# A change to a kernel

A Trainium2 kernel in Tile. Each change is traced through the code before it is run; then its result is given, and at the end why.

## The inputs

From the reference program:

~~~python
D_MODEL = 1024
BATCH = 1
SEQ = 256
DEPTH = 1
RET_WIDTH = D_MODEL
RET_HEADS = 8
RET_HEAD_DIM = RET_WIDTH // RET_HEADS
RET_CHUNK = 128
ROPE_BASE = 10000.0
LRU_WIDTH = D_MODEL
LRU_BLOCKS = 8
LRU_BLOCK_DIM = LRU_WIDTH // LRU_BLOCKS
LRU_C = 8.0
CONV_WIDTH = 4
MIX_WIDTH = RET_WIDTH + LRU_WIDTH
IN_SPLITS = (RET_WIDTH, 2 * RET_WIDTH, 3 * RET_WIDTH, 4 * RET_WIDTH, 4 * RET_WIDTH + LRU_WIDTH)
IN_WIDTH = 4 * RET_WIDTH + 2 * LRU_WIDTH
NORM_EPS = 1e-6
D_MIX = D_MODEL
HEAD_DIM = 64
ATTN_WIDTH = D_MIX // 2
CONV_WIDTH_2 = D_MIX // 4
POOL_WIDTH = D_MIX - ATTN_WIDTH - CONV_WIDTH_2
N_ATTN_HEADS = ATTN_WIDTH // HEAD_DIM
POOL_WINDOWS = (2, 4, 8, 16)
N_POOL_GROUPS = len(POOL_WINDOWS)
POOL_GROUP = POOL_WIDTH // N_POOL_GROUPS
CONV_K = 3
MOBA_BLOCK = 256
MOBA_TOP_K = 3
NUM_BUCKETS = 32
MAX_DISTANCE = 1024
D_FF = ((8 * D_MODEL // 3 + 255) // 256) * 256
IN_COLS = 3 * ATTN_WIDTH + 3 * CONV_WIDTH_2 + POOL_WIDTH
DEEPNORM_ALPHA = (2.0 * DEPTH) ** 0.25
def setup_inputs(seed=0):
    out = dict(first_inputs(seed))
    for name, value in second_inputs(seed + 1).items():
        if name != "x":
            out[name + "_2"] = value
    for name, value in third_inputs(seed + 2).items():
        if name != "x":
            out[name + "_3"] = value
    return out
def setup_inputs(seed=0):
    import zlib
    import numpy as np
    out = dict(_drawn_inputs(seed))
    spreads = {}
    factors = {'conv_b': 3.721,
     'gate_a_b': 8.0,
     'gate_x_b': 8.0,
     'mem_norm_3': 8.0,
     'ffn1_norm_3': 5.315,
     'xattn_norm_3': 8.0,
     'ffn2_norm_3': 5.523,
     'rwkv_w1_3': 8.0,
     'rwkv_w2_3': 8.0,
     'rwkv_a0_3': 6.872,
     'rwkv_k_k_3': 8.0,
     'rwkv_k_a_3': 5.341,
     'rwkv_ln_w_3': 6.423,
     'rwkv_ln_b_3': 8.0,
     'gmlp_v_norm_3': 33.467,
     'gmlp_b_s_3': 5.336}
    for name, (base, spread) in spreads.items():
        noise = np.random.default_rng([zlib.crc32(name.encode()), seed]).standard_normal(out[name].shape)
        drawn = base * np.exp(spread * noise) if base else spread * noise
        out[name] = __import__('jax').numpy.asarray(drawn.astype(out[name].dtype))
    for name, factor in factors.items():
        out[name] = (out[name] * factor).astype(out[name].dtype)
    return out
~~~

## The kernel

This version passes the check below. Parts that the changes do not touch are left out, as marked.

~~~python
import math
from contextlib import ExitStack
import numpy as np
import concourse.bass as bass
import concourse.tile as tile
from concourse import mybir
from concourse._compat import with_exitstack
F32 = mybir.dt.float32
R32 = mybir.dt.float32r
F16 = mybir.dt.float16
I32 = mybir.dt.int32
AF = mybir.ActivationFunctionType
ALU = mybir.AluOpType
AX = mybir.AxisListType
P = 128
T = 256
D = 1024
KD = D // P
FF = 2816
KF = FF // P
WB = 2048
# ... lines 22 to 90 left out
def _rwkv_consts():
# ... lines 92 to 99 left out
    parts = [sel, reset] + [level(b) for b in (2, 4, 8, 16)] + [-1.0 * level(1), c32 == r % 32, even, odd]
# ... lines 101 to 109 left out
    for n, key in enumerate(("in_q", "in_k", "in_v", "in_gr", "in_x", "in_gl")):
# ... lines 111 to 131 left out
    w["rw_r"], w["rw_k"], w["rw_v"] = _tiles(a[:, :D]), _tiles(a[:, D:2 * D]), _cols(a[:, 2 * D:])
# ... lines 133 to 155 left out
def arrays_of(i):
# ... lines 157 to 165 left out
    w1, a1, g1, w2, a2, g2 = (i[f"rwkv_{n}_3"][0] for n in ("w1", "a1", "g1", "w2", "a2", "g2"))
# ... lines 167 to 180 left out
        self.parts = parts
# ... lines 182 to 184 left out
class Net:
# ... lines 186 to 188 left out
    WHOLE = ("rw_k", "rw_v")
    def __init__(self, ctx, tc, io, plan):
# ... lines 191 to 201 left out
        self.raw, self.hl, self.cur, self.keep, self.limit, self.rest = {}, {}, [], 0, None, None
        self.pre, self.post, self.raws, self.wait = [], [], 2, False
# ... lines 204 to 206 left out
    def const(self, shape, dt=F32, tag=None):
        n = self.nm(tag or "c")
        return self.pc.tile(shape, dt, tag=n, name=n)
    def slot(self, shape, dt=F32):
        tag = self.free.pop(0)
        t = self.ps_.tile(shape, dt, tag=tag, name=self.nm(tag), bufs=1)
        self.used[id(t)] = (tag, t)
        return t
    def wide(self, kt):
        return Wide([self.slot([P, min(8, kt - k), T], R32) for k in range(0, kt, 8)])
    def drop(self, *ts):
        for t in sum([t.parts if isinstance(t, Wide) else [t] for t in ts], []):
            self.free.append(self.used.pop(id(t))[0])
    def tmp(self, tag, cols=T, dt=F32, bufs=10):
        return self.pt.tile([P, cols] if isinstance(cols, int) else cols, dt, tag=tag, name=self.nm(tag), bufs=bufs)
    def psum(self, tag="d", bufs=4, cols=512):
        return self.pp.tile([P, cols], F32, tag=tag, name=self.nm("ps" + tag), bufs=bufs)
# ... lines 224 to 226 left out
    def act(self, out, in_, func=AF.Identity, **kw):
        return self.nc.scalar.activation(out, in_, func, **kw)
    def stt(self, out, in0, scalar, in1, op0, op1):
        return self.nc.vector.scalar_tensor_tensor(out, in0, scalar, in1, op0=op0, op1=op1)
    def ts(self, out, in0, s1, s2=None, op0=ALU.mult, op1=None):
        if op1 is None:
            return self.nc.vector.tensor_scalar(out, in0, s1, None, op0=op0)
        return self.nc.vector.tensor_scalar(out, in0, s1, s2, op0=op0, op1=op1)
    def split(self, src, hi, lo, g=None, lazy=False):
        def head():
            if g is None:
                self.nc.scalar.copy(hi, src)
            else:
                self.act(hi, src, scale=g)
        def rest():
            if g is None:
                self.nc.vector.tensor_sub(lo, src, hi.bitcast(F32))
            else:
                self.stt(lo, src, g, hi.bitcast(F32), ALU.mult, ALU.subtract)
        if lazy:
            self.chain(head, rest)
        else:
            head()
            rest()
    def soon(self, f):
        self.later(1, f, post=True)
    def chain(self, *fs):
        for i, f in enumerate(fs):
            self.later(i + 1, f)
    def later(self, n, f, post=False):
        (self.post if post else self.pre).append([n, f])
# ... lines 258 to 264 left out
    def tick(self):
        self._run(self.pre)
    def tock(self):
        self._run(self.post)
    def drain(self):
        while self.pre or self.post:
            self.tick()
            self.tock()
    def _dma(self, chunks=1):
        key, j = self.plan[self.dma_i]
        t = self.slot([P, WB])
        n = WB // chunks
        for c in range(chunks):
            self.nc.sync.dma_start(t[:, c * n:(c + 1) * n], self.io["w_" + key][j][:, c * n:(c + 1) * n])
        self.raw[self.dma_i] = t
        self.dma_i += 1
    def _split(self):
# ... lines 282 to 285 left out
        hi, lo = (a[:, s] for a in self.hl[i])
        raw = self.raw[i]
        self._rest()
        self.nc.scalar.copy(hi, raw[:, s])
        def rest():
            self.nc.vector.tensor_sub(lo, raw[:, s], hi.bitcast(F32))
            if part:
                self.drop(self.raw.pop(i))
# ... lines 294 to 296 left out
    def _whole(self):
        i = self.split_i
        while i < min(self.dma_i, self.take_i + self.SPLIT) and self.plan[i][0] in self.WHOLE:
            self.hl[i] = (self.raw.pop(i),)
# ... lines 301 to 306 left out
    def pump(self, split=True):
        n = self.limit or len(self.plan)
        while (self.dma_i < min(n, self.split_i + self.AHEAD)
               and len(self.free) > self.keep + 2 * (self.dma_i >= self.split_i + self.part
                                                  + (1 if self.split_i < self.take_i + 2 else self.raws))):
            self._dma()
        self._whole()
        if not split or self.wait:
            return
        if (self.split_i < min(n, self.take_i + self.SPLIT, self.dma_i) and self.plan[self.split_i][0] not in self.WHOLE
                and (self.part or len(self.free) > self.keep + 1
                     and (self.split_i < self.take_i + 2 or min(n, self.split_i + self.raws) <= self.dma_i))):
            self._split()
        else:
            self._rest()
    def take(self, key, hold=False):
        i = self.take_i
        assert self.plan[i][0] == key, (self.plan[i], key)
        if not hold:
            self.done()
# ... lines 327 to 334 left out
        self.cur.append(self.hl.pop(i))
        return self.cur[-1]
    def done(self):
        for c in self.cur:
            self.drop(*c)
        self.cur = []
    def mul(self, out, a, b, first, last):
        mm = self.nc.tensor.matmul
        if len(a) == 1:
            mm(out, a[0], b[0], start=first, stop=last)
            return
# ... lines 346 to 358 stand in the diff
                    self.mul(ps[m][:, :T], [w[:, s] for w in blocks[b]], [a[:, k] for a in x], k == 0, k == kt - 1)
                if (k + 1) * n0 % 8 == 0:
                    self.pump()
                    self.tick()
                    if k < kt - 1:
                        self.tock()
            for m in range(n0):
                evict(m, ps[m])
            self.tock()
        for m in range(n0, mt):
            ps = self.psum()
            for k in range(kt):
                j = m * kt + k
                if j % 16 == 0:
                    block = self.take(key)
                s = slice((j % 16) * P, (j % 16 + 1) * P)
                self.mul(ps[:, :T], [w[:, s] for w in block], [a[:, k] for a in x], k == 0, k == kt - 1)
                if j % 8 == 7:
                    self.pump()
            if m % extra == extra - 1:
                self.pump()
                if kt > 16:
                    self.pump()
            if m == mt - 1:
                self._rest()
            self.tick()
            evict(m, ps)
            self.tock()
        if drain:
            self.drain()
    def linear_tok(self, key, x, ng, evict, drain=True, every=4, late=False):
        held = []
        for g in range(ng):
            block = self.take(key)
            ps = [self.psum() for _ in range(2)]
            for k in range(KD):
# ... lines 395 to 398 left out
                if k % 4 == 3:
                    self.pump()
                if k % every == every - 1:
                    self.tick()
# ... lines 403 to 405 left out
            if g or not late:
                for e in held:
                    evict(*e)
                held = []
            self.tock()
        if drain:
            self.drain()
    def rsqrt(self, y, v, a):
        self.ts(y.bitcast(I32), v.bitcast(I32), -0.5, 1597463007.0, ALU.mult, ALU.add)
        for _ in range(3):
# ... lines 416 to 418 left out
    def rms_start(self, gname, g0=0, halves=True):
        st = {"g": (gname, g0), "acc": self.tmp("acc", bufs=2), "xh": None}
# ... lines 421 to 423 left out
    def rms_feed(self, st, k, xk, lazy=True):
        if st["xh"] is not None:
            self.split(xk, st["xh"][:, k], st["xl"][:, k], self.col(st["g"][0], st["g"][1] + k), lazy=lazy)
        sq = self.tmp("t") if k else st["acc"]
        def square():
            self.act(sq, xk, AF.Square)
# ... lines 430 to 432 left out
        if lazy:
            self.chain(square, add)
# ... lines 435 to 437 left out
    def rms_stats(self, st, eps=1e-6, at=2):
        r = st["r"] = self.tmp("rB", bufs=2)
        def run():
            ps = self.psum("x")
            self.nc.tensor.matmul(ps[:, :T], self.mean, st["acc"], start=True, stop=True)
            v, a = self.tmp("nv", bufs=1), self.tmp("na", bufs=1)
# ... lines 444 to 451 left out
    def to_cols(self, rB, tag="rc"):
        rc = self.tmp(tag, 2, bufs=2)
        ps = self.psum("x")
        for t in range(2):
            self.nc.tensor.transpose(ps[:, t:t + 1], rB[0:1, t * P:(t + 1) * P], self.ident[0:1, 0:1])
        self.nc.vector.tensor_copy(rc, ps[:, :2])
        return rc
    def setup(self):
        nc, io = self.nc, self.io
        self.x = self.const([P, KD, T], tag="x")
        xf = self.x.rearrange("p k t -> p (k t)")
        self.vecs = self.const([P, NVEC], tag="vecs")
        nc.sync.dma_start(self.vecs, io["vecs"])
        for c in range(2):
            s = slice(c * WB // 2, (c + 1) * WB // 2)
            nc.sync.dma_start(xf[:, s], io["x0"][:, s])
        self._dma(2)
        misc = self.const([P, 256], tag="misc")
# ... lines 470 to 475 stand in the diff
        x = self.x
        st = self.rms_start("norm_in_g")
        xh, xl, acc = st["xh"], st["xl"], st["acc"]
        rope = self.slot([P, 4, T])
# ... lines 480 to 487 stand in the diff
            o = VOFF["lru_lambda"]
            lam = self.vecs[:, o:o + 8]
            self.stt(ab, lam, -1.0, lam, mul, ALU.max)
            self.act(u, ab, AF.Exp, scale=-1.0)
            self.ts(z2, u, 2.0, None, add)
            nc.vector.reciprocal(z2, z2)
            nc.vector.tensor_mul(z, u, z2)
            nc.vector.tensor_mul(z2, z, z)
            self.ts(u, z2, 1.0 / 19)
# ... lines 497 to 504 left out
        for k in range(KD):
            self.split(x[:, k], xh[:, k], xl[:, k], self.col("norm_in_g", k))
# ... lines 507 to 514 left out
        xr = self.slot([P, KD, T])
        xc = self.slot([P, KD, T])
        ra = self.slot([P, KD, T])
        th = self.slot([P, KD, T])
        ix = self.slot([P, KD, T])
        hl = ix
        def ev_x(m, ps):
            nc.vector.tensor_mul(xr[:, m], ps[:, :T], r)
            def last():
                self.act(xc[:, m], xr[:, m], scale=self.col("conv_w", 24 + m), bias=self.col("conv_b", m))
            def taps():
                for j in range(3):
                    d = 3 - j
                    self.stt(xc[:, m, d:], xr[:, m, :T - d], self.col("conv_w", 8 * j + m), xc[:, m, d:], mul, add)
            self.chain(last, taps, lambda: gate(m))
        def gate(n):
            ps = self.psum("x")
            nc.tensor.matmul(ps[:, :T], gates[:, 0, n], xc[:, n], start=True, stop=True)
            nc.tensor.matmul(ps[:, T:], gates[:, 1, n], xc[:, n], start=True, stop=True)
            def acts():
                self.act(ra[:, n], ps[:, :T], AF.Sigmoid, bias=self.col("gate_a_b", n))
                self.act(ix[:, n], ps[:, T:], AF.Sigmoid, bias=self.col("gate_x_b", n))
                self.act(th[:, n], ra[:, n], AF.Tanh, scale=s4[:, n:n + 1])
            self.soon(acts)
            self.later(1, lambda: nc.vector.tensor_mul(ix[:, n], ix[:, n], xc[:, n]))
        self.linear("in_x", (xh, xl), KD, 8, ev_x, drain=False, late=2)
# ... lines 541 to 543 left out
        nc.vector.tensor_mul(sinr, rope[:, 1], r)
        w = self.slot([P, KD, T])
        v = self.slot([P, 2, D])
        def roots():
            self.drop(xr, xc, gates)
            for n in range(8):
                self.act(ra[:, n], ra[:, n], AF.Exp, scale=s8[:, n:n + 1])
            for n in range(8):
                self.act(w[:, n], th[:, n], AF.Sqrt)
        def scan(n):
# ... lines 554 to 560 stand in the diff
            self.later(at, lambda n=n: scan(n))
        def ev_v(g, t, ps):
            self.act(v[:, t, g * 256:(g + 1) * 256], ps[:, :256], scale=rc[:, t:t + 1])
        self.linear_tok("in_v", (xh, xl), 4, ev_v, drain=False)
        q = self.slot([P, KD, T])
        k_ = self.slot([P, KD, T])
        dec = self.slot([P, 8, T])
        nc.sync.dma_start(dec.rearrange("p h t -> p (h t)"), io["decay"])
        def ev_rope(dst):
            def ev(m, ps):
                sw = self.tmp("t")
                nc.scalar.copy(sw[0:64], ps[64:128, :T])
                nc.scalar.copy(sw[64:128], ps[0:64, :T])
                nc.vector.tensor_mul(dst[:, m], ps[:, :T], cosr)
                def rest():
                    nc.vector.tensor_mul(sw, sw, sinr)
                    nc.vector.tensor_add(dst[:, m], dst[:, m], sw)
                self.later(1, rest)
            return ev
        self.keep = 1
        self.linear("in_q", (xh, xl), KD, 8, ev_rope(q), drain=False, late=0)
        orow = self.slot([P, 2, D])
        bst = self.tmp("bst", [P, 16, 6], bufs=1)
        bag = self.tmp("bag", [P, 16, 2], bufs=1)
        gv, gr, ga = (self.tmp(n, 16, bufs=1) for n in ("gv", "gr", "ga"))
        def scores(h):
            pk = self.psum("x")
            nc.tensor.matmul(pk[:, :T], k_[:, h, :P], q[:, h], start=True, stop=True)
            nc.tensor.matmul(pk[:, T:T + P], k_[:, h, P:], q[:, h, P:], start=True, stop=True)
            pt = self.tmp("e", 512, bufs=4)
# ... lines 591 to 593 left out
            self.soon(decay)
            self.later(1, lambda: attend(h, pt))
        def attend(h, pt):
            po = self.psum("x")
# ... lines 598 to 601 left out
            def copy():
                nc.scalar.copy(orow[:, :, h * P:(h + 1) * P], po[:, :T].rearrange("p (t e) -> p t e", t=2))
# ... lines 604 to 608 left out
            self.soon(copy)
# ... lines 610 to 612 left out
        def deviations():
            self.drop(q, k_, v, dec)
# ... lines 615 to 624 left out
        self.keep = 2
        self.linear("in_k", (xh, xl), KD, 8, ev_rope(k_), drain=False, late=0)
        self.keep = 0
        yh, yl = Wide([self.slot([P, KD, T], R32)]), Wide([self.slot([P, KD, T], R32)])
        def gate_out(k, ps, other):
# ... lines 630 to 635 left out
            def out():
                nc.vector.tensor_mul(g, o[0], g)
                self.split(g, yh[:, k], yl[:, k], lazy=True)
            self.chain(silu, out)
        self.later(8, lambda: self.drop(ra, th, w, rope))
        self.linear("in_gl", (xh, xl), KD, 8, lambda m, ps: gate_out(m, ps, lambda: hl[:, m]), drain=False, late=0)
        for y in (yh, yl):
            y.parts.append(self.slot([P, KD, T], R32))
        def turned(m):
            pt = self.psum("x")
            for t in range(2):
                nc.tensor.transpose(pt[:, t * P:(t + 1) * P], orow[:, t, m * P:(m + 1) * P], self.ident)
            return pt[:, :T]
        self.linear("in_gr", (xh, xl), KD, 8, lambda m, ps: gate_out(8 + m, ps, lambda: turned(m)), late=0)
        self.drop(xh, xl, orow, hl)
        st = self.rms_start("norm_out_g")
        self.mem_start()
        self.keep = 4
# ... lines 654 to 662 left out
    def ln_finish(self, st, gname, bname, nxt=None, units=(1, 3, 2)):
# ... lines 664 to 666 left out
        self.keep = 3
        late = self.fill(units[0])
        ps = self.psum("x")
# ... lines 670 to 682 left out
        ps = self.psum("x")
# ... lines 684 to 691 left out
        late = self.fill(units[2])
        ts = {}
# ... lines 694 to 709 left out
        self.drain()
# ... lines 711 to 713 left out
    def mem_start(self):
# ... lines 715 to 719 left out
        def end():
            self.drop(m)
            r = self.rms_stats(st, at=0)
            def copy():
                self.nc.vector.tensor_copy(self.mem_r, r)
                self.nc.vector.tensor_copy(self.mem_rc, self.to_cols(r))
# ... lines 726 to 728 left out
        self.later(8, end, post=True)
        self.mem_dram = self.pd.tile([2, P, WB], F32, name="mem_dram", tag="mem_dram")
        self.fill_n = 0
    def fill(self, n=1):
        out = []
        x = self.mem["xh"], self.mem["xl"]
        for u in range(self.fill_n, self.fill_n + n):
            ps = self.psum()
            if u == 0:
                self.mem_k = self.slot([P, KD, T])
            if u == 8:
                self.mem_v = self.slot([P, 2, D])
            if u % 2 == 0:
                self.mem_w = self.take("mem_k" if u < 8 else "mem_v")
            if u < 8:
                for k in range(KD):
                    s = slice((u % 2 * 8 + k) * P, (u % 2 * 8 + k + 1) * P)
                    self.mul(ps[:, :T], [w[:, s] for w in self.mem_w], [a[:, k] for a in x], k == 0, k == KD - 1)
                out.append(lambda u=u, ps=ps: self.nc.scalar.copy(self.mem_k[:, u], ps[:, :T]))
            else:
                g, t = divmod(u - 8, 2)
                for k in range(KD):
                    s, ts = slice(k * 256, (k + 1) * 256), slice(t * P, (t + 1) * P)
                    self.mul(ps[:, :T], [a[:, k, ts] for a in x], [w[:, s] for w in self.mem_w], k == 0, k == KD - 1)
                out.append(lambda g=g, t=t, ps=ps: self.act(self.mem_v[:, t, g * 256:(g + 1) * 256], ps[:, :T],
                                                            scale=self.mem_rc[:, t:t + 1]))
                if u == 15:
                    self.drop(*x)
            self.pump(split=False)
        self.fill_n += n
        return out
# ... lines 760 to 786 left out
    def block2(self, st):
# ... lines 788 to 790 left out
        bias = self.slot([P, 8, T])
        b = self.bias_dram
        nc.sync.dma_start(bias, bass.AP(tensor=b.tensor, offset=b.offset + 127, ap=[[383, P], [P * 384, 8], [1, T]]))
# ... lines 794 to 811 left out
        self.keep = 0
        S = self.tmp("asum", [P, 8, 2], bufs=1)
        mx = self.tmp("amax", [P, 8, 2], bufs=1)
        def soft(h):
# ... lines 816 to 820 left out
            parts = ((0, slice(0, P)), (1, slice(P, 384)))
# ... lines 822 to 850 left out
        def turned(m):
# ... lines 852 to 854 left out
            hi, lo = mh[:, 2 + m], ml[:, 2 + m]
            self.soon(lambda: nc.scalar.copy(hi, pt[:, :T]))
            self.later(1, lambda: nc.vector.tensor_sub(lo, pt[:, :T], hi.bitcast(F32)))
        self.linear("in2_qk", (xh, xl), KD, 8, ev_qk, drain=False)
# ... lines 859 to 862 left out
        self.linear_tok("in2_v", (xh, xl), 2, ev_v, drain=False)
        def ev_c(m, ps):
            p, i = ps[:, :T], m % 2
            if m < 2:
# ... lines 867 to 882 left out
                def mix():
                    pp = self.psum("x")
                    nc.tensor.matmul(pp[:, :T], pool[:, 2 * T + i * P:2 * T + (i + 1) * P], t, start=True, stop=True)
                    hi, g = mh[:, i], self.col("pool_scale_2", i)
                    self.soon(lambda: self.act(hi, pp[:, :T], scale=g))
                    self.later(1, lambda: self.stt(ml[:, i], pp[:, :T], g, hi.bitcast(F32), mul, ALU.subtract))
# ... lines 889 to 916 left out
        self.keep = 0
# ... lines 918 to 946 left out
    def residual(self, nxt, scale=None, r=None):
# ... lines 948 to 961 left out
        self.keep = 0
# ... lines 963 to 982 left out
    def xattn(self, st, l, nxt):
# ... lines 984 to 991 left out
        def soft(h):
# ... lines 993 to 1008 left out
            def scale():
# ... lines 1010 to 1038 left out
        self.linear(f"xq{l}", (xh, xl), KD, 8, ev, drain=False)
        self.drop(xh, xl)
        nxt = nxt()
        self.keep = 3
        self.linear(f"xo{l}", (oh, ol), KD, 8, self.residual(nxt))
        self.drop(oh, ol, q)
        self.rms_stats(nxt)
        return nxt
    def gmlp(self, st, nxt):
# ... lines 1048 to 1053 left out
        v = [self.slot([P, 2 * D]) for _ in range(2)]
        ss = self.tmp("gss", [P, 2, 8], bufs=1)
        rc = {}
        def ev_v(g, t, ps):
# ... lines 1058 to 1060 left out
            self.act(o, ps[:, :256], AF.Gelu_apprx_tanh, scale=rc[0][:, t:t + 1])
            sq = self.tmp("t")
            self.act(sq, o, AF.Square, accum_out=ss[:, t, g:g + 1])
        self.keep = 4
        self.linear_tok("gm_v", (xh, xl), 8, ev_v, late=True)
        sv, sr, sa = (self.tmp(n, 2, bufs=1) for n in ("sv", "sr", "sa"))
# ... lines 1067 to 1073 left out
        self.keep = 0
        def mix(m, u):
            pv = self.psum("x")
            for c in range(2):
                nc.tensor.matmul(pv[:, c * P:(c + 1) * P], v[c][:, m * P:(m + 1) * P], ws[:, m], start=True, stop=True)
            t = self.tmp("t")
            def out():
                self.stt(t.rearrange("p (c t) -> p c t", c=2), pv[:, :T].rearrange("p (c t) -> p c t", c=2),
                         self.col("gmlp_v_norm_3", m), bs[:, m:m + 1].to_broadcast([P, 2, P]), ALU.mult, ALU.add)
                nc.vector.tensor_mul(t, t, u)
                self.split(t, yh[:, m], yl[:, m], lazy=True)
            self.later(1, out)
        def ev_u(m, ps):
            u = self.tmp("t")
            nc.vector.tensor_mul(u, ps[:, :T], r)
            def gelu():
                self.act(u, u, AF.Gelu_apprx_tanh)
                mix(m, u)
            self.later(1, gelu)
        self.linear("gm_u", (xh, xl), KD, 16, ev_u, late=0)
        self.drop(xh, xl, ws, bs, *v)
        nxt = nxt()
        self.linear("gm_o", (yh, yl), 16, 8, self.residual(nxt))
        self.drop(yh, yl)
        self.rms_stats(nxt)
        return nxt
    def rwkv(self, st, nxt):
        nc, io, x, r = self.nc, self.io, self.x, st["r"]
        mm, mul, add = nc.tensor.matmul, ALU.mult, ALU.add
        flat = lambda a: a.rearrange("p a b -> p (a b)")
        NDEC = math.exp(-0.5)
        self.done()
        cst = self.slot([P, 1218 + 2 * T])
        nc.sync.dma_start(cst[:, :1218], io["rwc"])
        nt = cst[:8, 1218:].rearrange("p (f t) -> p f t", f=2)
# ... lines 1109 to 1113 left out
        wl = [self.slot([P, WB]) for _ in range(3)]
        for t, n in zip(wl, ("lora1", "lora2", "lora3")):
            nc.sync.dma_start(t[:, :io[n].shape[1]], io[n])
        h, dx = self.slot([P, KD, T]), self.slot([P, KD, T])
        parts = lambda key: ([self.slot([P, KD, T])] if key in self.WHOLE else
                             [self.slot([P, KD, T], R32) for _ in range(2)])
        xk = parts("rw_k")
        cols = self.tmp("rwcol", [P, 6, 8], bufs=1)
        vec = lambda n: self.vecs[:, VOFF[n]:VOFF[n] + 8]
        w0h, a0h, kah, kb = (cols[:, i] for i in range(4))
        selr = cols[:, 4:6].rearrange("p a b -> p (a b)").rearrange("p (m f) -> p m f", f=2)
        self.ts(w0h, vec("rwkv_w0_3"), 0.5)
        self.ts(a0h, vec("rwkv_a0_3"), 0.5)
        self.ts(kah, vec("rwkv_k_a_3"), 0.5)
        self.ts(kb, kah, -1.0, 1.0, mul, add)
        for m in range(8):
            self.ts(selr[:, m], sel, self.col("rwkv_r_k_3", m))
        def mix(out, i, k):
            self.stt(out, dx[:, k], self.col("rwkv_mu_3", 8 * i + k), h[:, k], mul, add)
        def mixed(i, k, dst):
# ... lines 1134 to 1191 stand in the diff
                self.act(lt[:, s, P:], psl[s][:, P:288], AF.Tanh, scale=0.5)
                nc.vector.tensor_copy(lt[:, s, 64:P], psl[s][:, 64:P])
                self.ts(lt[:, s, P:], lt[:, s, P:], 0.5, 0.5, mul, add)
            self.later(1, turn)
        def turn():
            pt = [self.psum("x") for _ in range(2)]
            for n, (c, w) in enumerate(((0, P), (P, P), (T, 32))):
                for s in range(2):
                    o = n % 2 * T + s * P
                    nc.tensor.transpose(pt[n // 2][:w, o:o + P], lt[:, s, c:c + w], self.ident)
            def copy():
# ... lines 1203 to 1211 stand in the diff
            if i == m == 0:
                sums.append(self.psum("x"))
            for s in range(2):
                c = i * 32 + s * 16 + 2 * m
                mm(sums[0][:, c:c + 2], t[:, s * P:(s + 1) * P], sl, start=True, stop=True)
        sqs = []
        def ev_k(m, ps):
            if m % 2 == 0:
                sqs.append(self.tmp("e", 512, bufs=4))
            sq = sqs[-1][:, m % 2 * T:m % 2 * T + T]
            nc.scalar.copy(outer(BK, m), q4(ps[:, :T]))
# ... lines 1223 to 1253 stand in the diff
            mm(ps[:, :T], wl[1][:64, s], tw[:64, 0], start=True, stop=True)
# ... lines 1255 to 1264 stand in the diff
                self.act(ta, pa[:, :T], AF.Tanh, scale=0.5, bias=a0h[:, m:m + 1])
                nc.scalar.copy(g[:, m], ps[:, T:])
                self.act(ka, ta, scale=kah[:, m:m + 1], bias=kb[:, m:m + 1])
                self.act(L, L, bias=self.one)
            def scan():
# ... lines 1270 to 1275 stand in the diff
                nc.gpsimd.memset(pe[:, :, 0:1], 1.0)
                self.act(ip, L, AF.Exp, scale=NDEC / 2)
                self.act(pe[:, :, 1:], L.rearrange("p (c s) -> p c s", c=4), AF.Exp, scale=-NDEC / 2)
            def scaled():
                self.stt(ta, ta, 1.0, ip, add, mul)
# ... lines 1281 to 1291 stand in the diff
            if m % 2 == 0:
                G.append(self.slot([P, 4, 4, P]))
# ... lines 1294 to 1300 stand in the diff
                nc.vector.tensor_mul(Gh(2 * m + hd).rearrange("p (a e) c -> p a e c", e=2),
                                     ps.rearrange("p (a e c) -> p a e c", a=2, e=2),
                                     gmask[:, None].to_broadcast([P, 2, 2, P]))
        def by_tokens(m):
            if m % 4 == 0:
                BT.append(self.slot([P, 4, 4, P]))
            bk = BK[m // 4][:, m % 4].rearrange("p c (e q) s -> p (c e) (q s)", e=2)
            t = self.tmp("e", 512, bufs=4)
            nc.vector.tensor_mul(t.rearrange("p (c s) -> p c s", c=4), bk, pend[:, m, :, None].to_broadcast([P, 4, P]))
            pt = self.psum("x")
            for c in range(4):
                nc.tensor.transpose(pt[:, c * P:(c + 1) * P], t[:, c * P:(c + 1) * P], self.ident)
            nc.scalar.copy(flat(BT[m // 4][:, m % 4]), pt)
            if m % 4 == 3:
                self.drop(BK[m // 4])
        blk = [slice(32 * i, 32 * i + 32) for i in range(4)]
        copies = [nc.scalar.copy, nc.vector.tensor_copy]
        dram = [self.pd.tile([P, 32, 32], F32, name=n, tag=n) for n in ("low_dram", "inv_dram")]
        sq = lambda a: a.rearrange("p (s t) -> p s t", s=32)
        def send(i):
            gq = G[i].rearrange("p h (c e) t -> p h c e t", e=2)
            for n, s in enumerate(blk):
                o = 32 * n + 8 * i
                nc.sync.dma_start(dram[0][o:o + 8].rearrange("q s t -> s q t"), gq[s, :, :, 1 - n // 2, s])
        def fetch():
            uy.append(self.slot([P, WB]))
# ... lines 1327 to 1330 left out
        def column(s):
            u, y = sq(uy[0][:, :1024]), sq(uy[0][:, 1024:])
            j, t = s + 1, 31 - s
            w = self.tmp("t")[:, :j * t].rearrange("p (j t) -> p j t", j=j)
            nc.vector.tensor_mul(w, u[:, s:j, j:].to_broadcast([P, j, t]), y[:, :j, s:j].to_broadcast([P, j, t]))
            nc.vector.tensor_sub(y[:, :j, j:], y[:, :j, j:], w)
        def gather():
            inv.append(self.slot([P, 32, 64]))
            nc.gpsimd.memset(flat(inv[0]), 0.0)
            nc.sync.dma_start(dram[1], sq(uy[0][:, 1024:]))
            for n, s in enumerate(blk):
                nc.sync.dma_start(inv[0][s, :, blk[n % 2]], dram[1][s].rearrange("q j t -> j q t"))
        uy, inv = [], []
        def beside(i):
# ... lines 1345 to 1347 left out
            def across():
                ps[0] = self.psum("x")
                for p in range(8):
                    hd, cp = divmod(8 * i + p, 2)
                    for n, c in ((0, 2 * cp + 1), (2, 2 * cp)):
                        mm(ps[0][blk[n + 1], at(p)], Gh(hd)[blk[n], c, blk[n + 1]], X[blk[n], 8 * i + p],
                           start=True, stop=True)
                for n in (0, 2):
                    copies[n // 2](flat(X[blk[n + 1], 8 * i:8 * i + 8]), ps[0][blk[n + 1], :T])
            def corner():
                ps[0] = self.psum("x")
                for p in range(8):
                    for n in (0, 2):
                        mm(ps[0][blk[n], at(p)], X[blk[n + 1], 8 * i + p], inv[0][blk[n + 1], 8 * i + p, blk[1]],
                           start=True, stop=True)
                for n in (0, 2):
                    self.ts(inv[0][blk[n], 8 * i:8 * i + 8, blk[1]], ps[0][blk[n], :T].rearrange("p (a c) -> p a c", c=32), -1.0)
            return across, corner
        def zipped(steps, n):
            def run():
                for f in steps[:n]:
                    f()
                del steps[:n]
# ... lines 1371 to 1392 stand in the diff
                nc.scalar.copy(SV[t][s, e, gr * 256:(gr + 1) * 256], ps[s, :256])
        self.keep, self.limit = 0, self.take_i + 4
        self.linear_tok("rw_v", xv, 4, ev_v, drain=False, every=2)
        self.done()
        self.drop(*xv)
        nc.vector.tensor_copy(nn[:, 3], sums[0][:, 32:64].rearrange("p (s h) -> p s h", s=2))
        bonus = nn[:, 3]
        self.drain()
        self.drop(cst)
# ... lines 1402 to 1406 left out
        bst = self.tmp("bst2", [P, 16, 6], bufs=1)
        bag = self.tmp("bag2", [P, 32, 2], bufs=1)
        gn = self.tmp("gn", [P, 3, 32], bufs=1)
# ... lines 1410 to 1412 left out
        key = [slice(64 * f, 64 * f + 64) for f in range(2)]
        def chain(q):
# ... lines 1415 to 1417 left out
            def state(out, c, k, first):
                for f in range(2):
                    for m in ms:
                        mm(out[f][:, at(m)], AR[q][key[f], m % 4, c // 2, k], ST[key[f], m], start=first and m == ms[0],
                           stop=True, skip_group_check=True)
            def direct(c):
                a0 = 64 - 64 * (c % 2)
                for f in range(2):
                    ps = self.psum("d")
                    R[f], Y[f] = ps[:, :T], ps[:, T:]
                    for m in ms:
                        mm(R[f][rows[c][1], at(m)], Gh(2 * m + f)[:, c, a0:a0 + 64], svf(c)[:, m, f],
                           start=m == ms[0], stop=c == 0, skip_group_check=True)
# ... lines 1431 to 1436 left out
            def solve(c):
                e = c % 2
                pv, pb = rows[c]
                ps = self.psum("x")
                for f in range(2):
                    for m in ms:
                        o = f * T + (m - 4 * q) * 64
                        mm(ps[pb, o:o + 64], inv[0][pb, 4 * m + 2 * f + c // 2], Rs[pb, f, m], start=True, stop=True)
                self.act(svf(c)[pb, mq, 0], m4(ps[pb, :T]), scale=-1.0)
# ... lines 1446 to 1448 left out
            def step(c):
                if c < 3:
                    ps = self.psum("x")
                    for f in range(2):
                        for m in ms:
                            mm(ps[key[f], at(m)], BT[q][:, m % 4, c, key[f]], svf(c)[:, m, f], start=True, stop=True)
                    if c:
                        nc.vector.tensor_mul(SD[:, mq], ST[:, mq], pend[:, mq, c:c + 1].to_broadcast([P, 4, 64]))
# ... lines 1457 to 1460 left out
                for f in range(2):
                    for m in ms:
                        mm(Y[f][rows[c][0], at(m)], Gh(2 * m + f)[:, c, r0:r0 + 64], svf(c)[:, m, f],
                           start=c == 0 and m == ms[0], stop=True, skip_group_check=True)
# ... lines 1465 to 1503 left out
        for direct, _, _, _ in chains:
# ... lines 1505 to 1528 left out
        self.drain()
# ... lines 1530 to 1536 left out
        self.drain()
# ... lines 1538 to 1543 left out
    def final(self, st):
        self.drain()
# ... lines 1546 to 1551 left out
def program(tc, io, plan, dev=None):
    with ExitStack() as ctx:
# ... lines 1554 to 1563 left out
        if dev == "b1":
            st = net.block1()
            net.drain()
# ... lines 1567 to 1576 left out
        elif dev == "rwkv":
            net.mem_start()
            net.drain()
# ... lines 1580 to 1582 left out
            net.drain()
            st = net.rwkv(begin("mix_norm_3", halves=False), start("xattn_norm_3"))
            net.store()
        elif dev == "xat":
            net.mem_start()
            net.drain()
# ... lines 1589 to 1591 left out
            net.drain()
# ... lines 1593 to 1622 left out
~~~

## The check

Each version is built for the chip and then run in the instruction-level simulator with its race detector on. The run must end, and the outputs must be finite and agree with the reference within bounds. A version can fail by a data race, a semaphore race, a deadlock, NaN or inf, wrong values, a read of memory that it has not written, or a refusal by the build. The simulator fills memory that was never written with NaN and refuses most reads of bytes that still belong to an earlier tile. Tile gives a tile its slot at its first write; tiles of one tag take their slots in the order in which the code first writes them, while other ready work may be reordered; a deadlock over slots is found when the kernel is built.

## Change 1, to the kernel above

~~~diff
--- before.py
+++ after.py
@@ -346,13 +346,15 @@
         mm(out, a[0], b[0], start=first, stop=False)
         mm(out, a[0], b[1], start=False, stop=False)
         mm(out, a[1], b[0], start=False, stop=last)
-    def linear(self, key, x, kt, mt, evict, drain=True, late=None, extra=None):
+    def linear(self, key, x, kt, mt, evict, drain=True, late=None, extra=None, before=None):
         n0 = {8: 4, 16: 2}.get(kt, 0) if late is None else late
         extra = extra or (1 if kt > 8 else 4)
         if n0:
             blocks = [self.take(key, hold=b > 0) for b in range(n0 * kt // 16)]
             ps = [self.psum("xd"[m > 1]) for m in range(n0)]
             for k in range(kt):
+                if before:
+                    before(k)
                 for m in range(n0):
                     b, j = divmod(m * kt + k, 16)
                     s = slice(j * P, (j + 1) * P)
@@ -470,6 +472,8 @@
         nc.sync.dma_start(misc, io["misc"])
         self._dma()
         self.ident, self.mean = misc[:, :P], misc[:, P:]
+        self.one = self.const([P, 1], tag="one")
+        nc.gpsimd.memset(self.one, 1.0)
     def block1(self):
         nc, io = self.nc, self.io
         mul, add = ALU.mult, ALU.add
@@ -480,8 +484,6 @@
         nc.sync.dma_start(rope[:, :2].rearrange("p a t -> p (a t)"), io["rope"])
         gates = self.slot([P, 2, 8, P])
         nc.sync.dma_start(gates.rearrange("p a n o -> p (a n o)"), io["gates"])
-        one = self.one = self.const([P, 1], tag="one")
-        nc.gpsimd.memset(one, 1.0)
         sp = self.const([P, 6, 8], tag="softplus")
         ab, u, z, z2, s4, s8 = (sp[:, i] for i in range(6))
         def softplus():
@@ -554,7 +556,7 @@
             self.stt(th[:, n], ra[:, n], 1.0, th[:, n], add, mul)
             self.stt(w[:, n], ra[:, n], 1.0, w[:, n], add, mul)
             nc.vector.tensor_mul(w[:, n], w[:, n], ix[:, n])
-            self.act(th[:, n], th[:, n], scale=-1.0, bias=one)
+            self.act(th[:, n], th[:, n], scale=-1.0, bias=self.one)
             self.later(1, lambda: nc.vector.tensor_tensor_scan(hl[:, n], th[:, n], w[:, n], 0.0, op0=mul, op1=add))
         self.later(5, roots)
         for n, at in enumerate((7, 9, 11, 14, 16, 19, 21, 23)):
@@ -1134,58 +1136,56 @@
             if len(dst) == 1:
                 mix(dst[0][:, k], i, k)
                 return
-            t = self.tmp("t")
+            t, hi, lo = self.tmp("t"), dst[0][:, k], dst[1][:, k]
             mix(t, i, k)
-            self.split(t, dst[0][:, k], dst[1][:, k], lazy=True)
-        self.keep, self.wait = 2, True
-        late = self.fill(2)
-        self.drain()
-        for k in range(KD):
-            if k in (1, 3):
-                for f in late:
-                    f()
-                late = self.fill(1)
+            self.soon(lambda: nc.scalar.copy(hi, t))
+            self.later(1, lambda: nc.vector.tensor_sub(lo, t, hi.bitcast(F32)))
+        c1 = wl[0][:, :1024].rearrange("p (k c) -> p k c", k=KD)
+        g1 = wl[2][:, :1280].rearrange("p (k c) -> p k c", k=KD)
+        ts = {}
+        def inputs(k):
             self.stt(h[:, k], x[:, k], self.col("mix_norm_3", k), r, mul, mul)
             nc.vector.tensor_sub(dx[:, k, 1:], h[:, k, :T - 1], h[:, k, 1:])
             self.ts(dx[:, k, 0:1], h[:, k, 0:1], -1.0)
-            mixed(2, k, xk)
-            self.tick()
-            self.pump()
-        self.drain()
-        for f in late:
-            f()
+            mix(xk[0][:, k], 2, k)
+            ts[k] = [self.tmp("t") for _ in range(3)]
+            for t, i in zip(ts[k], (1, 4, 5)):
+                mix(t, i, k)
+        self.keep, self.wait = 2, True
+        for n in range(2):
+            late = self.fill(2)
+            if n == 0:
+                self.drain()
+            for f in late:
+                f()
+            inputs(n)
         self.done()
         self.mem_store(1, self.mem_v)
         BK = []
         def room():
             BK.extend(self.slot([P, 4, 2, 4, 64]) for _ in range(2))
-            self.keep, self.wait = 2, False
+            self.keep, self.wait = 6, False
         self.later(4, room)
-        xr = parts("rw_r")
-        self.keep = 2
+        self.keep = 8
         inner = lambda b, m: b[m // 4][:, m % 4, :, 1:3]
         outer = lambda b, m: b[m // 4][:, m % 4, :, 0::3]
         q4 = lambda t: t.rearrange("p (c e s) -> p c e s", c=2, e=2)
         psl, sums = [], []
-        c1 = wl[0][:, :1024].rearrange("p (k c) -> p k c", k=KD)
-        g1 = wl[2][:, :1280].rearrange("p (k c) -> p k c", k=KD)
         lt = wl[2][:, :576].rearrange("p (s c) -> p s c", s=2)
         tw = wl[2][:, 1280:].rearrange("p (n t) -> p n t", n=3)
         def lora(k):
-            ts = []
-            for i in (1, 4, 5):
-                ts.append(self.tmp("t"))
-                mix(ts[-1], i, k)
-            def products():
-                if k == 0:
-                    psl.extend(self.psum("x") for _ in range(2))
-                for n, (t, w, c) in enumerate(zip(ts, (c1[:, k, :64], c1[:, k, 64:], g1[:, k]), (0, 64, P))):
-                    for s in range(2):
-                        mm(psl[s][:, c:c + w.shape[1]], t[:, s * P:(s + 1) * P], w, start=k == n == 0, stop=k == 7,
-                           skip_group_check=True)
-                if k == 7:
-                    self.soon(squash)
-            self.later(1, products)
+            if k == 0:
+                psl.extend(self.psum("x") for _ in range(2))
+            for n, (t, w, c) in enumerate(zip(ts.pop(k), (c1[:, k, :64], c1[:, k, 64:], g1[:, k]), (0, 64, P))):
+                for s in range(2):
+                    mm(psl[s][:, c:c + w.shape[1]], t[:, s * P:(s + 1) * P], w, start=k == n == 0, stop=k == 7,
+                       skip_group_check=True)
+            if k == 7:
+                self.soon(squash)
+        def before(k):
+            lora(k)
+            if k + 2 < KD:
+                inputs(k + 2)
         def squash():
             for s in range(2):
                 self.act(lt[:, s, :64], psl[s][:, :64], AF.Tanh)
@@ -1203,9 +1203,7 @@
                 nc.scalar.copy(tw[:, :2].rearrange("p n t -> p (n t)"), pt[0])
                 nc.vector.tensor_copy(tw[:32, 2], pt[1][:32, :T])
             self.soon(copy)
-        for k in range(KD):
-            self.later(2 + k // 2, lambda k=k: lora(k), post=True)
-            self.later(1 + k * 6 // 8, lambda k=k: mixed(0, k, xr))
+        xr = []
         pend = self.tmp("pend", [P, KD, 4], bufs=1)
         nn = self.tmp("rwn", [P, 4, 2, 16], bufs=1)
         def total(i, m, t, sl):
@@ -1223,31 +1221,18 @@
             self.act(inner(BK, m), q4(ps[:, :T]), scale=self.col("rwkv_k_k_3", m))
             self.act(sq, ps[:, :T], AF.Square, scale=self.col("rwkv_k_k_3", m))
             self.later(1, lambda: total(0, m, sq, sel))
-        def norms():
-            nv, n_, na = (nn[:, i] for i in range(3))
-            self.ts(nv, sums[0][:, :32].rearrange("p (s h) -> p s h", s=2), 1e-24, None, ALU.max)
+        def norms(f):
+            nv, n_, na = (nn[:, i, :, 8 * f:8 * f + 8] for i in range(3))
+            self.ts(nv, sums[0][:, :32].rearrange("p (s h) -> p s h", s=2)[:, :, 8 * f:8 * f + 8], 1e-24, None, ALU.max)
             self.rsqrt(n_, nv, na)
-            self.later(1, turn_norms)
-        def turn_norms():
+            self.later(1, lambda: turn_norms(f))
+        def turn_norms(f):
             ps = self.psum("x")
-            for f in range(2):
-                for s in range(2):
-                    nc.tensor.transpose(ps[:8, f * T + s * P:f * T + (s + 1) * P], nn[:, 1, s, 8 * f:8 * f + 8], self.ident)
-            self.soon(lambda: nc.scalar.copy(flat(nt), ps[:8]))
-        self.later(9, norms, post=True)
-        self.linear("rw_k", xk, KD, 8, ev_k, drain=False, late=4)
-        self.done()
-        self.drop(*xk)
-        xv = parts("rw_v")
-        for k in range(KD):
-            self.later(1 + k // 2, lambda k=k: mixed(3, k, xv))
-        def mixes_end():
-            self.drop(h, dx)
-            self.keep = 2
-        self.later(5, mixes_end)
-        AR = [self.slot([P, 4, 2, 4, 64]) for _ in range(2)]
-        self.keep = 0
-        g, ring = self.slot([P, KD, T]), self.slot([P, KD, T])
+            for s in range(2):
+                nc.tensor.transpose(ps[:8, s * P:(s + 1) * P], nn[:, 1, s, 8 * f:8 * f + 8], self.ident)
+            self.soon(lambda: nc.scalar.copy(nt[:, f], ps[:8, :T]))
+        self.later(5, lambda: norms(0), post=True)
+        self.later(9, lambda: norms(1), post=True)
         def lora2(m):
             ps, pa = self.psum("x"), self.psum("x")
             s, s2 = slice(m * P, (m + 1) * P), slice(1024 + m * P, 1024 + (m + 1) * P)
@@ -1255,10 +1240,10 @@
             mm(ps[:, T:], wl[1][:, s2], tw[:, 1], start=True, stop=False)
             mm(ps[:, T:], wl[0][:32, s2], tw[:32, 2], start=False, stop=True)
             mm(pa[:, :T], wl[1][64:, s], tw[64:, 0], start=True, stop=True)
-            L, ta, ka = self.tmp("t"), ring[:, m % 4], ring[:, 4 + m % 4]
-            ip, pe = self.tmp("t"), self.tmp("e", 512, bufs=4)
+            g, ring = late
+            L, ta, ka = self.tmp("t"), ring[:, m % 3], ring[:, 3 + m % 5]
             kr, rho, alpha, beta = outer(BK, m), outer(AR, m), inner(AR, m), inner(BK, m)
-            pe = pe[:, :260].rearrange("p (c s) -> p c s", c=4)
+            ip = pe = None
             p4 = lambda i: pe[:, :, i:i + 64].rearrange("p (c e) s -> p c e s", e=2)
             def acts():
                 self.act(L, ps[:, :T], AF.Tanh, scale=0.5, bias=w0h[:, m:m + 1])
@@ -1270,6 +1255,8 @@
                 nc.vector.tensor_tensor_scan(L, reset, L, 0.0, op0=mul, op1=add)
                 nc.vector.tensor_mul(q4(ka), kr, q4(ka))
             def exps():
+                nonlocal ip, pe
+                ip, pe = self.tmp("t"), self.tmp("e", 512, bufs=4)[:, :260].rearrange("p (c s) -> p c s", c=4)
                 nb = self.psum("x")
                 mm(nb[:, :T], heads[:, m % 4], nt[:, m // 4], start=True, stop=True)
                 self.soon(lambda: nc.vector.tensor_mul(beta, beta, q4(nb[:, :T])))
@@ -1281,11 +1268,12 @@
                 nc.vector.tensor_mul(alpha, beta, p4(0))
                 self.stt(beta, q4(ta), 0.5, beta, mul, mul)
                 nc.vector.tensor_mul(kr, q4(ka), q4(ip))
+                nc.gpsimd.tensor_copy(pend[:, m], pe[:, :, 64])
+            def with_r():
                 nc.vector.tensor_mul(q4(ka), rho, q4(ka))
                 nc.vector.tensor_mul(rho, rho, p4(1))
-                nc.gpsimd.tensor_copy(pend[:, m], pe[:, :, 64])
             self.soon(acts)
-            self.chain(scan, exps, scaled, lambda: total(1, m, ka, selr[:, m]))
+            self.chain(scan, exps, scaled, with_r, lambda: total(1, m, ka, selr[:, m]))
         G, BT = [], []
         Gh = lambda hd: G[hd // 4][:, hd % 4]
         def gram(m):
@@ -1294,7 +1282,7 @@
                 self.keep = max(self.keep - 1, 0)
             ar, bk = (b[m // 4][:, m % 4].rearrange("p c (e q) s -> p (c e) (q s)", e=2) for b in (AR, BK))
             for hd in range(2):
-                ps = self.psum("xd"[m < 4])
+                ps = self.psum("xd"[m < 5])
                 s = slice(64 * hd, 64 * hd + 64)
                 for c in range(4):
                     mm(ps[:, c * P:(c + 1) * P], bk[s, c], ar[s, c], start=True, stop=True)
@@ -1371,22 +1359,43 @@
                 if steps:
                     self.later(1, run)
             self.later(1, run)
+        AR, late = [], []
+        def room_r():
+            xr.extend(parts("rw_r"))
+            AR.extend(self.slot([P, 4, 2, 4, 64]) for _ in range(2))
+            late.extend(self.slot([P, KD, T]) for _ in range(2))
+            self.keep = 1
+        self.later(5, room_r)
+        for k in range(KD):
+            self.later(5 + k // 3, lambda k=k: mixed(0, k, xr))
         for m in range(8):
-            self.later(m + 1, lambda m=m: lora2(m))
-            self.later(m + 5 + (m < 2), lambda m=m: gram(m))
+            self.later(m + 6, lambda m=m: lora2(m))
+            self.later(m + 11, lambda m=m: gram(m))
             if m % 2:
-                self.later(m + 5 + (m < 2), lambda m=m: send(m // 2))
+                self.later(m + 11, lambda m=m: send(m // 2))
+        self.linear("rw_k", xk, KD, 8, ev_k, drain=False, late=4, before=before)
+        self.done()
+        self.drop(*xk)
+        xv = parts("rw_v")
+        for k in range(KD):
+            self.later(1 + k // 2, lambda k=k: mixed(3, k, xv))
+        def mixes_end():
+            self.drop(h, dx)
+            self.keep = 2
+        self.later(4, mixes_end)
+        self.keep = 1
+        g, ring = late
         self.linear("rw_r", xr, KD, 8, lambda m, ps: nc.scalar.copy(outer(AR, m), q4(ps[:, :T])), drain=False, late=0)
         self.drop(*xr, *wl)
         SV = [self.slot([P, 2, D]) for _ in range(2)]
-        self.later(5, lambda: self.drop(ring))
+        self.later(3, lambda: self.drop(ring))
         for t in range(2):
             for e in range(2):
                 nc.gpsimd.memset(SV[t][64 - 64 * e:P - 64 * e, e], 0.0)
-        self.later(5, fetch)
+        self.later(3, fetch)
         for m in range(8):
-            self.later(4 + m, lambda m=m: by_tokens(m))
-        self.later(7, lambda: zipped([lambda s=s: column(s) for s in range(31)] + [gather], 4))
+            self.later(3 + m, lambda m=m: by_tokens(m))
+        self.later(5, lambda: zipped([lambda s=s: column(s) for s in range(31)] + [gather], 4))
         def ev_v(gr, t, ps):
             for e in range(2):
                 s = slice(64 * e, 64 * e + 64)
~~~

### Trace

1. The hunks in order.
   - `linear` gains `before(k)`, called at each k of the late part.
   - `self.one` and its gpsimd memset move from `block1` to `setup`; block1's scan uses `self.one`.
   - `mixed` puts hi on the post list and lo on the next tick.
   - `inputs(k)` writes h, dx, `xk[0][:, k]` and three "t" tiles in `ts[k]`. Fills become 2+2, and `keep` becomes 8, then 6.
   - `lora(k)` reads `ts.pop(k)`.
   - `norms` and `turn_norms` run per half f.
   - `lora2` takes `g, ring = late`, with ring indices m%3 and 3+m%5; ip and pe are made in `exps`, and `with_r` is a new link.
   - `gram` uses tag "d" for m<5.
   - `room_r` allocates xr, AR and late (six slots) at tick 5; the later() numbers shift.

2. `self.one`: `const` gives [P,1] F32 and the Pool memset into SBUF is legal. Both readers, in block1's scan and rwkv's `acts`, use the attribute name, and the writer comes earlier in code. Closed.

3. Fills: the old code ran 2+1+1 and the new runs 2+2, both four units, so `fill_n` advances alike and u==15 still drops the memory inputs. Both evictions stand before `self.mem_store(1, self.mem_v)`. Closed.

4. Does `linear` read xk before it is written? `inputs(0)` and `inputs(1)` run first. `before(0)` calls `lora(0)`, then `inputs(2)`; `before(5)` calls `inputs(7)`; `before(6)` and `before(7)` only call `lora`. Column k is written two trips ahead of its matmul.

5. "t" slots, 10: six are live after `inputs(1)`. Each `before` up to `before(5)` consumes three, then makes three, so six stay live. No later reader is needed to free an earlier tile. Closed.

6. Tick clock for rw_k: n0=4 and kt=8 tick at k=1,3,5,7, so 4 ticks, with tocks at 1,3,5 and one after the evictions. Then m=4..7 give ticks 5 to 8. rw_r with late=0 gives ticks 9 to 16. rw_v gives 17 to 32.

7. BK: `room` at tick 4 (k=7) precedes `ev_k(0)`. `lora(7)` in `before(7)` puts `squash` on tock 4. `turn` comes at tick 5 and tw is written at tock 5; `lora2(0)` reads it at tick 6. lt overlays g1, but `squash` writes lt only after `lora(7)` has read g1. Tile orders that write after read.

8. xr: `room_r` is registered before the mixes, so at tick 5 it runs first. Mixes run at 5+k//3: ticks 5, 6, 7. The last hi is at tock 7 and the last lo at tick 8. rw_k ends at tick 8, so xr is complete before `linear("rw_r", ...)`.

9. Does `norms(0)` read sums columns not yet written? It reads s*16+0..7, the totals of m=0..3. Those evictions precede tock 4, the totals run at tick 5, and `norms(0)` is at tock 5. For f=1, `ev_k(7)` follows tick 8, its total is at tick 9, and `norms(1)` is at tock 9. The slice keeps f=0 away from unwritten columns. `start=True` clears bits only, and nothing accumulates across those columns, as the Trainium skill says of PSUM.

10. nt: half 0 is copied at tock 6, half 1 at tock 10. `exps(m)` runs at tick m+8: `exps(0)` at 8 reads half 0 and `exps(4)` at 12 reads half 1. Both are ordered.

11. `with_r(m)` reads rho = `outer(AR, m)`. rw_r evicts m after tick 9+m. `lora2(m)` is at m+6, scan +7, exps +8, scaled +9, with_r at m+10. For m=0 the write follows tick 9 and the read is at 10; for m=7, 16 and 17. The margin is one tick and it holds. The nonlocal ip and pe are set at m+8, and `p4` looks pe up when called.

12. Ring reuse: ta at m%3 is last read in `scaled` at tick m+9, and `acts(m+3)` writes at tock m+9, later. ka at 3+m%5 is last read by total at tick m+11, and `acts(m+5)` is at tock m+11. Indices reach 7 at most. Both hold.

13. `gram(m)` at m+11 needs kr, alpha, beta (m+9) and rho (m+10): ready. `send(3)` is at tick 18 and `fetch` at 19. The ring drop at 19 follows total(7) at 18. wl drops after tick 16, past `lora2(7)` at 13. h and dx drop at tick 12, after the xv mixes of the same tick, which are registered earlier. By_tokens(m) at 19+m follows `gram(7)` at 18.

14. PSUM tag "x", 4 bufs. At tick 10 there are sums, ps and pa of `lora2(4)`, the tile of `turn_norms(1)`, and nb of `exps(2)`: five wanted. Is that a deadlock? ps and pa are read by `acts(4)`, whose other inputs (ring 1, freed by scaled(1), and fresh ring 7) need nothing of the waiting fifth tile. Tile may run those ready reads first, so the fifth only waits. In rw_k's late part two linear tiles and two psl make exactly four, with no other "x" until tick 5. Gram with m=5 at tick 16 comes after nb(7) at tick 15.

15. Tag "e", 4 bufs: pe lives from m+8 to m+10, and `with_r(m)` stands before `exps(m+2)` in the list, so few pe live together. With sqs of m=6,7 at tick 9 three are live. Closed.

16. Slots: `room_r` needs six at tick 5. `keep` 8 falls to 6 as BK takes two, so no later pump takes them. Fixed use at its most before G[0] is cst 1, wl 3, h, dx, xk or xv 1, BK 2, xr 2, AR 2, late 2, together 15, the same as in the old code before G[0]. G[0] now comes at tick 11, before h and dx drop at 12; `keep = 1` holds one for it. For `gram(6)` at tick 17, dropping xr and wl gives five and SV takes two; the first rw_v pump is at k=3, after tick 17 at k=1. The number of slots, AHEAD, and weights loaded while keep was 2 are in left-out lines, so `free.pop` cannot be fully settled.

17. Forecast: every moved read has its writer earlier in code. The riskiest new access is `with_r` reading AR one tick after its eviction, closed by `self.chain(scan, exps, scaled, with_r, ...)` from tick m+6. What remains is the unseen slot total, which would show as a build refusal. A pass is expected.

Verdict before the run: it passes the check (chance of passing: 77 in 100).

### Result

The version passed the check.

## Why change 1 passed

A near version read memory that it had not written, or went out of bounds:

~~~text
RuntimeError: Attempt to read data for sbuf tensor s13_975_9051 (id: 694) accessed memory that's potentially conflicting with
  - s13_253_2142 (line 212, 
~~~

From that version to this one:

~~~diff
--- before.py
+++ after.py
@@ -1137,7 +1137,8 @@
                 mix(dst[0][:, k], i, k)
                 return
-            t = self.tmp("t")
+            t, hi, lo = self.tmp("t"), dst[0][:, k], dst[1][:, k]
             mix(t, i, k)
-            self.split(t, dst[0][:, k], dst[1][:, k], lazy=True)
+            self.soon(lambda: nc.scalar.copy(hi, t))
+            self.later(1, lambda: nc.vector.tensor_sub(lo, t, hi.bitcast(F32)))
         c1 = wl[0][:, :1024].rearrange("p (k c) -> p k c", k=KD)
         g1 = wl[2][:, :1280].rearrange("p (k c) -> p k c", k=KD)
@@ -1367,5 +1368,5 @@
         self.later(5, room_r)
         for k in range(KD):
-            self.later(5 + k // 2, lambda k=k: mixed(0, k, xr))
+            self.later(5 + k // 3, lambda k=k: mixed(0, k, xr))
         for m in range(8):
             self.later(m + 6, lambda m=m: lora2(m))
~~~

The tightest place is the operand `xr`. `self.linear("rw_r", ..., late=0)` issues all eight k of m=0 before its first `self.tick()`, the ninth from the start of rw_k. Everything in `xr` must therefore be emitted by tick 8.

`5 + k // 3` puts the last mixes at tick 7. `self.soon(... copy(hi, t))` emits hi at tock 7, and `self.later(1, ...)` emits lo at tick 8.

The near version used `5 + k // 2` with `split(..., lazy=True)`, which is `chain(head, rest)`: hi one tick after the mix, lo two.
- k=4,5 mixed at tick 7, lo at tick 9.
- k=6,7 mixed at tick 8, hi at 9, lo at 10.

The m=0 matmuls thus stood in the code before the writes of lo columns 4 to 7 and hi columns 6 and 7. Those bytes still belonged to the slot's earlier tile, as in "s13_975_9051 ... potentially conflicting with s13_253_2142". That the new tile is one half of `xr` is likely; the message does not say.

By count, either edit alone leaves lo of k=6,7 at tick 9 (not run). The deciding rule comes from the code and the check: Tile orders a read only behind writes already traced.

On a chip. No chip run of this version is shown, and a pass in the simulator leaves that open.

The trace in hindsight. The forecast was right. Step 8 decided it: with the eight ticks counted in step 6, "The last hi is at tock 7 and the last lo at tick 8", before rw_r starts. Step 17 named `with_r` as the riskiest access, with its one-tick margin; `xr` has none to spare, since its last write falls on the last tick before rw_r. The pass settles the slot doubt of step 16 and the PSUM "x" question of step 14 for the build. Step 16 rested on left-out lines (slot count, AHEAD), as it said. The tick counts also rest on the left-out body of `_run`.

To carry over. When deferred callbacks fill an operand of a later matmul loop, count the tick of the last low-half write, adding each nested delay, and compare it with the last tick before the loop's first output reads every column.
